# A change to a kernel

A Trainium2 kernel in raw Bass. Each change is traced through the code before it is run; then its result is given, and at the end why.

## The inputs

From the reference program:

~~~python
D_MODEL = 1024
BATCH = 1
SEQ = 512
DEPTH = 1
N_HEADS = 8
HEAD_DIM = 64
N_KV_GROUPS = 2
HEADS_PER_GROUP = N_HEADS // N_KV_GROUPS
ATTN_WIDTH = N_HEADS * HEAD_DIM
KV_WIDTH = N_KV_GROUPS * HEAD_DIM
CMP_BLOCK = 32
CMP_STRIDE = 16
CMP_HIDDEN = 128
SEL_BLOCK = 64
SEL_TOP = 16
WINDOW = 512
Q_CHUNK = 64
FORCE_BONUS = 1.0e4
NEG_INF = -1.0e30
CONV_CH = 512
CONV_WIDTH = 31
FFN_DIM = 2816
FFN_CONV_WIDTH = 3
NORM_EPS = 1e-6
IN_SIZES = (ATTN_WIDTH, KV_WIDTH, KV_WIDTH, KV_WIDTH, KV_WIDTH, KV_WIDTH, KV_WIDTH,
            3 * N_HEADS, 2 * CONV_CH, 2 * D_MODEL)
N_IN = sum(IN_SIZES)
MIX_WIDTH = D_MODEL
ATTN_HEAD_DIM = 64
ATTN_WIDTH_2 = MIX_WIDTH // 2
ATTN_HEADS = ATTN_WIDTH_2 // ATTN_HEAD_DIM
ATTN_KV_HEADS = ATTN_HEADS // 4
ATTN_KV_WIDTH = ATTN_KV_HEADS * ATTN_HEAD_DIM
WINDOW_2 = 128
ATTN_BLOCK = 128
HGRN_KEY_DIM = 128
HGRN_WIDTH = MIX_WIDTH - ATTN_WIDTH_2
HGRN_HEADS = HGRN_WIDTH // HGRN_KEY_DIM
HGRN_VAL_DIM = HGRN_WIDTH // HGRN_HEADS
N_MOD = 6
def setup_inputs(seed=0):
    out = dict(first_inputs(seed))
    for name, value in second_inputs(seed + 1).items():
        if name != "x":
            out[name + "_2"] = value
    return out
def setup_inputs(seed=0):
    import zlib
    import numpy as np
    out = dict(_drawn_inputs(seed))
    spreads = {}
    factors = {'cmp_pe_k': 8.0,
     'cmp_pe_v': 2.763,
     'conv_dw_b': 3.592,
     'conv_ln_g': 2.725,
     'conv_ln_b': 7.485,
     'ffn_dw_b': 3.975,
     'mix_norm_g_2': 4.079,
     'b_in_2': 3.925,
     'attn_sinks_2': 64.0,
     'attn_out_g_2': 23.265,
     'hgrn_lb_logits_2': 8.0,
     'hgrn_out_g_2': 7.863,
     'ffn_norm_g_2': 3.659,
     'conv_b_2': 26.377}
    for name, (base, spread) in spreads.items():
        noise = np.random.default_rng([zlib.crc32(name.encode()), seed]).standard_normal(out[name].shape)
        drawn = base * np.exp(spread * noise) if base else spread * noise
        out[name] = __import__('jax').numpy.asarray(drawn.astype(out[name].dtype))
    for name, factor in factors.items():
        out[name] = (out[name] * factor).astype(out[name].dtype)
    return out
~~~

## The kernel

This version passes the check below. Parts that the changes do not touch are left out, as marked.

~~~python
import numpy as np
import concourse.bass as bass
from concourse import mybir
from contextlib import ExitStack
F32 = mybir.dt.float32
F32R = mybir.dt.float32r
I32 = mybir.dt.int32
U8 = mybir.dt.uint8
ALU = mybir.AluOpType
ACT = mybir.ActivationFunctionType
AX = mybir.AxisListType
P = 128
D = 1024
T = 512
KD = D // P
QT = T // P
HEADS = 8
DH = 64
PAIRS = HEADS // 2
CMP_BLOCK, CMP_STRIDE = 32, 16
NCMP = (T - CMP_BLOCK) // CMP_STRIDE + 1
# ... lines 22 to 24 left out
FFN = 2816
FT = FFN // P
# ... lines 27 to 31 left out
HG = 4
NMOD = 6
LEVELS = [1, 2, 4, 8, 16, 32, 64]
S_CMP, S_Q, S_K, S_V, S_U, S_MERGE = 0, 2, 6, 8, 10, 18
# ... lines 36 to 42 stand in the diff
CHUNKS += [(b, (2 * c, 2 * c + 1), n) for n, b in enumerate(ALL[:-1]) for c in range(2)]
CHUNKS += [(256, (h,), len(ALL) - 1) for h in range(HG)]
# ... lines 45 to 50 stand in the diff
    return j + EARLY_CHUNKS if 0 <= j < len(CHUNKS) - EARLY_CHUNKS else None
def off_chunk_at(j):
# ... lines 53 to 58 left out
def small_rows():
    sizes = [("norm1_g", 8), ("norm2_g", 8), ("final_g", 8), ("mix_norm_g_2", 8), ("ffn_norm_g_2", 8),
# ... lines 61 to 67 stand in the diff
        where[name] = (at, n)
        at += n
    return where, at
def evacuations():
    bank, freed = {}, {}
    count = {"act": 0, "dve": 0}
    def out(s, who):
        count[who] += 1
        freed[s] = (who, count[who])
# ... lines 77 to 86 left out
    for s in range(S_END):
# ... lines 88 to 95 left out
        elif s < S_DOWN:
            out(s, "dve")
# ... lines 98 to 111 stand in the diff
            out(s, "dve")
        elif (s - S_DOWN2) % 6 >= 4:
            out(s, "dve")
    return bank, freed
def build(nc, a, out):
    where, n_small = small_rows()
    BANK, FREED = evacuations()
    NSM = (n_small + P - 1) // P
    ctx = ExitStack()
    with ctx:
        base = (nc.sbuf_base + 63) // 64 * 64
        end = nc.sbuf_usable_end
        offset = [base]
        def sb(name, shape, dtype=F32, at=None):
            size = int(np.prod(shape[1:])) * (1 if dtype == U8 else 4)
            if at is None:
                at = offset[0]
                offset[0] += (size + 31) // 32 * 32
            assert at + size <= end, (name, at, size, end)
            return nc.alloc_sbuf_tensor_at(name, list(shape), dtype, offset=at)
        def sem(name):
            return nc.alloc_semaphore(name)
        raw = [sb(f"raw{i}", [P, 2048]) for i in range(2)]
        w_hi = [sb(f"w_hi{i}", [P, 8, P], F32R) for i in range(4)]
        w_lo = [sb(f"w_lo{i}", [P, 8, P], F32R) for i in range(4)]
        xT = sb("xT", [P, KD, T])
        h_at = offset[0]
        h_hi = sb("h_hi", [P, KD, T], F32R)
        h_lo = sb("h_lo", [P, KD, T], F32R)
        ident = sb("ident", [P, P])
        ones = sb("ones", [P, P])
# ... lines 143 to 145 left out
        sq = sb("sq", [P, 2, T])
        hn = sb("hn", [P, 2, T])
        mod = sb("mod", [P, NMOD * KD])
        gain2 = sb("gain2", [P, 2, KD])
        cond = sb("cond", [P, KD])
# ... lines 151 to 155 left out
        gates = sb("gates", [P, QT, 24])
# ... lines 157 to 159 left out
        vN = sb("vN", [P, 2, QT, P])
        mg_at = offset[0]
        mg = sb("mg", [P, 2 * KD, T])
        w1 = [sb(f"w1_{n}", [P, CMP_BLOCK, P], at=mg_at + n * 16384) for n in range(2)]
# ... lines 164 to 168 left out
        wg_hi = sb("wg_hi", [P, KD, 24], F32R, at=acc_at + 5120)
        wg_lo = sb("wg_lo", [P, KD, 24], F32R, at=acc_at + 6144)
# ... lines 171 to 176 left out
        hc = sb("hc", [P, 3, 2, 2, 32])
# ... lines 178 to 184 left out
        blk = sb("blk", [P, 2, CMP_BLOCK, NCMP], at=sc_at + 8192)
# ... lines 186 to 194 left out
        top1 = offset[0]
        offset[0] = G0
        g_hi = sb("g_hi", [P, FT, T], F32R)
# ... lines 198 to 206 stand in the diff
        v2N = sb("v2N", [P, QT, P])
        hq = sb("hq", [P, HG, T])
# ... lines 209 to 213 left out
        iN = sb("iN", [P, QT, T])
        qd = sb("qd", [P, HG, T // 2])
        kd = sb("kd", [P, HG, T])
# ... lines 217 to 229 stand in the diff
        ps = [nc.alloc_psum_tensor(f"ps{i}", [P, 512], F32) for i in range(8)]
        raw_in = [sem(f"raw_in{i}") for i in range(2)]
# ... lines 232 to 238 stand in the diff
        squared, summed, rooted, inverted = sem("squared"), sem("summed"), sem("rooted"), sem("inverted")
        normed, n_hi, n_lo = sem("normed"), sem("n_hi"), sem("n_lo")
        blocks_ready, hid_done, hid_copied, gelu_parts, gelu_done = (
            sem("blocks_ready"), sem("hid_done"), sem("hid_copied"), sem("gelu_parts"), sem("gelu_done"))
        cmp_kv_done, cmp_kv_copied = sem("cmp_kv_done"), sem("cmp_kv_copied")
        wg_split_hi, wg_split, gate_done, gate_ready = sem("wg_split_hi"), sem("wg_split"), sem("gate_done"), sem("gate_ready")
        sig_ready, cbias_ready = sem("sig_ready"), sem("cbias_ready")
# ... lines 246 to 249 left out
        pc_copied, ps_copied, pw_copied = sem("pc_copied"), sem("ps_copied"), sem("pw_copied")
        pv_done, o_copied = sem("pv_done"), sem("o_copied")
        tap_done, ln_sum, ln_centred, ln_sq, ln_sqsum, ln_root, ln_norm, cv_ready, cv_hi_done, cv_lo_done = (
            sem("tap_done"), sem("ln_sum"), sem("ln_centred"), sem("ln_sq"), sem("ln_sqsum"), sem("ln_root"),
            sem("ln_norm"), sem("cv_ready"), sem("cv_hi_done"), sem("cv_lo_done"))
        att_hi_done, att_lo_done, gate_sig = sem("att_hi_done"), sem("att_lo_done"), sem("gate_sig")
        merged, m_hi, m_lo = sem("merged"), sem("m_hi"), sem("m_lo")
# ... lines 257 to 263 stand in the diff
            sem("f_ready"), sem("k_scaled"), sem("q_scaled"), sem("chunk_done"), sem("lvl_done"),
            sem("sel_done"), sem("off_copied"), sem("f_merged"), sem("g_merged"))
        setup2 = sem("setup2")
# ... lines 267 to 269 left out
        n2_sq, n2_sum, n2_root, n2_norm, n2_hi, n2_lo = (
            sem("n2_sq"), sem("n2_sum"), sem("n2_root"), sem("n2_norm"), sem("n2_hi"), sem("n2_lo"))
        av_done, av_copied, r_sq, r_sum, r_var, r_inv, r_root, r_norm, r_hi, r_lo, gate2_silu = (
            sem("av_done"), sem("av_copied"), sem("r_sq"), sem("r_sum"), sem("r_var"), sem("r_inv"), sem("r_root"),
# ... lines 274 to 279 stand in the diff
            return sm[:, at + i:at + i + n] if isinstance(i, int) else sm[:, bass.ds(i + at, n)]
        def k_tiles(w, rows_from, nk, c0, n=2 * P):
            return w[rows_from:rows_from + nk * P, bass.ds(c0, n)].rearrange("(k p) n -> p k n", p=P)
        def standard(w, c0, u, nk=KD, r0=0):
# ... lines 284 to 289 left out
        def paired_rows(w, c0, u, nk_dst=PAIRS, more=None):
# ... lines 291 to 351 left out
        def wait_bank(eng, s, shift=0):
            prev = max((t for t in range(s) if BANK[t] == BANK[s] and t in FREED), default=None)
            if prev is not None:
                who, n = FREED[prev]
                eng.wait_ge(freed[who], n + shift)
# ... lines 357 to 367 left out
        ITEMS = [(i, g, t) for i in range(PAIRS) for g in range(2) for t in range(QT)]
        NI = len(ITEMS)
        FIRST_KEYS = [max(0, t - 1) for t in range(QT)]
        def small_dmas(pool):
# ... lines 372 to 387 left out
                put(name, a[name].rearrange("(r c) -> r c", c=P))
# ... lines 389 to 395 stand in the diff
                put("attn_out_g_2", as_rows(a["attn_out_g_2"][:, g * 256:(g + 1) * 256], DH), g * DH, (g + 1) * DH)
                put("pe_k", a["cmp_pe_k"][0], g * DH, (g + 1) * DH)
# ... lines 398 to 400 left out
        def tables2(pool, link):
            pool.wait_ge(tile_done, S_FH)
            link(pool.memset(dist2[:, :], 0.0))
            link(pool.affine_select(out=dist2[:, :], in_=dist2[:, :], compare_op=ALU.is_ge, fill=MASKED,
                                    base=P, pattern=[[-1, 2 * P]], channel_multiplier=1))
            link(pool.affine_select(out=dist2[:, :], in_=dist2[:, :], compare_op=ALU.is_ge, fill=MASKED,
                                    base=-1, pattern=[[1, 2 * P]], channel_multiplier=-1))
# ... lines 408 to 431 stand in the diff
        def hgrn_pool(pool, lo):
            s = S_Q2
            pool.wait_ge(f_ready, 2 * HG)
# ... lines 435 to 455 left out
        def _(sp):
            for t in range(QT):
                sp.dma_start(x_in[:, t, :], a["x"][0, t * P:(t + 1) * P, :]).then_inc(x_loaded, 16)
            def unit(n):
                if n >= 2:
                    sp.wait_ge(lo_done, 2 * n - 2)
                for dst, src in LOADS[n]:
                    sp.dma_start(dst, src).then_inc(raw_in[n % 2], 16)
            unit(0)
            unit(1)
            for n, w in enumerate(("cmp_k_w1", "cmp_v_w1")):
# ... lines 467 to 504 stand in the diff
            with sp.Fori(0, FT // 2) as i:
                for half in range(2):
                    n = u0 + half
                    sp.wait_ge(lo_done, i * 4 + (2 * n - 2))
# ... lines 509 to 520 left out
            def link(ins):
                chain[0] += 1
                ins.then_inc(pool_chain, 1)
                pool.wait_ge(pool_chain, chain[0])
# ... lines 525 to 567 left out
        def _(act):
            chain = [0]
            def link(ins):
                chain[0] += 1
                ins.then_inc(act_chain, 1)
                act.wait_ge(act_chain, chain[0])
# ... lines 574 to 584 left out
            def evac(s, dst, func=ACT.Copy, src=None, **kw):
                act.wait_ge(tile_done, s + 1)
                act.activation(dst, ps[BANK[s]][:, :] if src is None else src, func, **kw).then_inc(freed["act"], 1)
# ... lines 588 to 623 left out
            for s in range(S_CMP, S_U):
# ... lines 625 to 627 left out
                if s < S_K:
                    evac(s, qT[:, s - S_Q, :], scale=-SCALE)
# ... lines 630 to 646 stand in the diff
                    act.activation(sgt[j % 2], ps[BANK[s]][:, :], ACT.Sigmoid).then_inc(freed["act"], 1)
# ... lines 648 to 754 left out
            def act_down(s0, norm):
                for n in range(25):
                    if n >= 5 and n % 6 in (5, 0):
                        square(norm, (n - 5) // 6 * 2 + (n % 6 == 0))
                    if n < 24:
# ... lines 760 to 787 stand in the diff
                    L = P if t == 0 else 2 * P
# ... lines 789 to 803 left out
                if c is not None:
# ... lines 805 to 810 left out
                    else:
                        dst, src = off[:, heads[0], 256:768], bank[:, :]
                    act.activation(dst, src, ACT.Copy).then_inc(off_copied, 1)
                hd = av_at(j - 1)
                if hd is not None:
# ... lines 816 to 821 stand in the diff
                n = gh_at(j)
                if n is not None:
# ... lines 824 to 862 left out
        def _(dve):
            chain = [0]
            def link(ins):
                chain[0] += 1
                ins.then_inc(dve_chain, 1)
                dve.wait_ge(dve_chain, chain[0])
# ... lines 869 to 915 left out
            for n in range(2):
# ... lines 917 to 919 left out
                for half in range(2):
                    b = blk[:, n, half * 16:(half + 1) * 16, :]
                    tok = src[:, half * 16:half * 16 + NCMP * CMP_STRIDE].rearrange("p (m i) -> p i m", i=CMP_STRIDE)
# ... lines 923 to 934 stand in the diff
            def glu(n):
                s = S_U + n // 2 * 4 + n % 2
                dve.wait_ge(freed["act"], FREED[s + 2][1])
# ... lines 938 to 946 left out
            for g in range(2):
# ... lines 948 to 953 left out
                link(dve.tensor_reduce(low, x, AX.X, ALU.min))
                dve.tensor_tensor(x, x, low.unsqueeze(2).to_broadcast([P, 16, NCMP]), ALU.subtract).then_inc(cx_ready, 1)
# ... lines 956 to 962 stand in the diff
                                       gc, ALU.mult))
                link(dve.tensor_tensor(x, x, r.unsqueeze(2).to_broadcast([P, 16, NCMP]), ALU.mult))
# ... lines 965 to 1046 left out
            for m in range(KD + 1):
                if m < KD:
# ... lines 1049 to 1053 left out
                    dve.wait_ge(freed["dve"], FREED[s][1])
                    dve.tensor_tensor(mg[:, m, :], mg[:, m, :], mg[:, KD + m, :], ALU.add).then_inc(merged, 1)
                if m:
# ... lines 1057 to 1066 stand in the diff
                wide = FT if second else 2 * FT
                per = 2 if second else 4
                dve.sem_inc(g_lo_done, 2)
                with dve.Fori(0, FT // 2) as i:
                    for j in range(4):
# ... lines 1072 to 1082 left out
                        dve.scalar_tensor_tensor(out=u[:, t, 1:T], in0=src[:, 0:T - 1], scalar=col(wname, m + wide),
                                                 in1=u[:, t, 1:T], op0=ALU.mult, op1=ALU.add).then_inc(tap1_done, 1)
# ... lines 1085 to 1090 stand in the diff
                            dve.sem_inc(prod_done, 1)
                        else:
# ... lines 1093 to 1095 left out
                    for t in range(2):
                        k = i * 2 + t
                        dve.wait_ge(g_hi_done, i * 2 + (second * FT + t + 1))
# ... lines 1099 to 1114 stand in the diff
                dve.wait_ge(freed["act"], FREED[S_FH + h][1])
                dve.tensor_scalar(hf[:, h, :], hf[:, h, :], lower[:, 3, h:h + 1], lower[:, 2, h:h + 1],
# ... lines 1117 to 1130 stand in the diff
                if n:
                    dve.wait_ge(lvl_done, n)
                dst = qd[:, :, :].rearrange("p h t -> p (h t)").rearrange("p (m c) -> p m c", c=b)
# ... lines 1134 to 1143 left out
            def take_scores(c):
                kind, heads, n = CHUNKS[c]
                if n is not None and kind > 64:
# ... lines 1147 to 1159 stand in the diff
                if nxt is not None and nxt != CHUNKS[c][2]:
                    if nxt:
                        merge_decays(nxt - 1)
# ... lines 1163 to 1171 stand in the diff
                    h = i + 4 * g
                    L = P if t == 0 else 2 * P
# ... lines 1174 to 1207 left out
                dve.scalar_tensor_tensor(out=q2T[:, i, :], in0=q2T[:, i, :], scalar=col("attn_out_g_2", i),
                                         in1=rstd[:, :], op0=ALU.mult, op1=ALU.mult).then_inc(n2_norm, 1)
# ... lines 1210 to 1235 left out
        def _(pe):
            def split_product(out_ap, w, wl, x, xl, first, last):
                pe.matmul(out_ap, w, x, start=first, stop=False)
                pe.matmul(out_ap, w, xl, start=False, stop=False)
                return pe.matmul(out_ap, wl, x, start=False, stop=last)
            def tile(s, x, xl, k0=0, first=True, last=True, part=(0, None), ready=None, signal=True):
                nk = DEPTH_OF[s]
                lo_k, hi_k = part[0], nk if part[1] is None else part[1]
                if lo_k == 0:
                    pe.wait_ge(lo_done, s + 1)
                    if first:
                        wait_bank(pe, s)
                for k in range(lo_k, hi_k):
                    if ready is not None:
                        pe.wait_ge(ready[0], ready[1] + k0 + k + 1)
                    ins = split_product(ps[BANK[s]][:, :], w_hi[s % 4][:, k, :], w_lo[s % 4][:, k, :],
# ... lines 1252 to 1266 stand in the diff
            def norm_sums(n):
# ... lines 1268 to 1282 left out
            pe.wait_ge(x_copied, KD)
# ... lines 1284 to 1307 stand in the diff
                    for g in range(2):
# ... lines 1309 to 1314 left out
                if s == S_U + 3:
                    pe.wait_ge(cmp_kv_copied, 1)
                    pe.wait_ge(freed["act"], FREED[S_U - 1][1])
                    for g in range(2):
                        for t in range(QT):
                            for i in range(PAIRS):
                                n = (t * PAIRS + i) * 32
                                ins = pe.matmul(ps[4 + g][:, n:n + NCMP], qT[g * DH:(g + 1) * DH, i, t * P:(t + 1) * P],
# ... lines 1323 to 1329 stand in the diff
                    i, g, t = ITEMS[j]
# ... lines 1331 to 1373 left out
            for c in range(CC):
                pe.wait_ge(ln_sq, c + 1)
                pe.matmul(ps[5][:, :], ones[:, :], sq[:, c % 2, :], start=c == 0, stop=c == CC - 1).then_inc(ln_sqsum, 1)
            for s in range(S_ATTN + 1, S_CONV):
                tile(s, att_hi, att_lo)
# ... lines 1379 to 1398 stand in the diff
                with pe.Fori(0, FT // 2) as i:
                    for j in range(4):
                        s = s0 + j
                        pe.wait_ge(lo_done, i * 4 + (s + 1))
                        pe.wait_ge(freed["dve"], i * 4 + (FREED[s][1] - 4))
                        for k in range(KD):
# ... lines 1405 to 1412 stand in the diff
                for n in range(24):
                    k0, nk = PARTS[n // 2 % 3]
                    if n >= 6 and n % 6 in (0, 1):
                        norm_sum(norm, (n // 6 - 1) * 2 + n % 6)
# ... lines 1417 to 1430 stand in the diff
                if c >= 2:
                    if c - 2 < N_SEL:
                        pe.wait_ge(sel_done, c - 1)
# ... lines 1434 to 1458 left out
                if c + 1 == len(CHUNKS) or CHUNKS[c + 1][2] != n:
# ... lines 1460 to 1472 stand in the diff
                    L = P if t == 0 else 2 * P
# ... lines 1474 to 1566 left out
~~~

## The check

Each version is built for the chip and then run in the instruction-level simulator with its race detector on. The run must end, and the outputs must be finite and agree with the reference within bounds. A version can fail by a data race, a semaphore race, a deadlock, NaN or inf, wrong values, a read of memory that it has not written, or a refusal by the build. The simulator fills memory that was never written with NaN and refuses most reads of bytes that still belong to an earlier tile.

## Change 1, to the kernel above

~~~diff
--- before.py
+++ after.py
@@ -36,7 +36,8 @@
 S_ATTN, S_CONV, S_OUT, S_UP, S_DOWN = 34, 42, 50, 58, 102
 S_FH, S_QH, S_IH, S_Q2, S_KV2, S_GH = 126, 130, 134, 138, 142, 144
 S_OUT2, S_UP2, S_DOWN2, S_END = 148, 156, 200, 224
-ADA_EARLY = 4
+ADA_EARLY = 6
+ADA_UP = FT
 ALL = LEVELS + [128, 256]
 GELU_C = 0.7978845608028654
 CHUNKS = [(1, (h,), None) for h in range(HG)]
@@ -45,6 +46,7 @@
 N_SEL = HG + 2 * len(LEVELS)
 CHUNK_BANK = [3, 7]
 R_BANK = 1
+V_BANK = [2, 4, 2, 4, 5]
 OFF_AT = {(0, 1): 0, (2, 3): 128, (0, 2): 256, (0, 3): 384, (1, 2): 512, (1, 3): 640}
 EARLY_CHUNKS = S_GH - S_Q2
 def chunk_at(j):
@@ -61,7 +63,7 @@
              ("final_norm_g_2", 8), ("c_2", 8), ("conv_dw_b", 4), ("conv_ln_g", 4), ("conv_ln_b", 4),
              ("ada_b_2", 48), ("hgrn_out_g_2", 4), ("hgrn_lb_logits_2", 8), ("conv_dw_w", 124),
              ("ffn_dw_w", 132), ("ffn_dw_b", 44), ("conv_w_2", 66), ("conv_b_2", 22),
-             ("bq", 4), ("attn_out_g_2", 4), ("bk", 1), ("bqh", 4), ("bfh", 4), ("bgh", 4),
+             ("bq", 4), ("attn_out_g_2", 4), ("bk", 1), ("bv", 1), ("bqh", 4), ("bfh", 4), ("bih", 4), ("bgh", 4),
              ("pe_k", 32), ("pe_v", 32)]
     at, where = 0, {}
     for name, n in sizes:
@@ -98,14 +100,6 @@
         elif s < S_FH:
             if (s - S_DOWN) % 6 >= 4:
                 out(s, "dve")
-        elif s < S_IH:
-            out(s, "act")
-        elif s < S_Q2:
-            out(s, "dve")
-        elif s < S_KV2 + 1:
-            out(s, "act")
-        elif s < S_GH:
-            out(s, "dve")
         elif s < S_OUT2:
             out(s, "act")
         elif s < S_DOWN2:
@@ -198,9 +192,10 @@
         g_lo = sb("g_lo", [P, FT, T], F32R)
         ada_at = offset[0]
         ada = [sb(f"ada{n}", [P, KD, P], at=ada_at + 4096 * n) for n in range(2)]
+        ada_sum = [sb(f"ada_sum{n}", [P, P], at=ada_at + 8192 + 512 * n) for n in range(2)]
         ua = sq
         uv = hn
-        assert max(top1, ada_at + 8192) <= end
+        assert max(top1, ada_at + 9216) <= end
         offset[0] = G0
         q2T = sb("q2T", [P, PAIRS, T])
         k2T = sb("k2T", [P, T])
@@ -217,13 +212,12 @@
         hs = sb("hs", [P, HG, T])
         off_at = offset[0]
         off = sb("off", [P, HG, 768])
-        mask = sb("mask", [P, len(LEVELS), T], U8)
-        eye8 = sb("eye8", [P, T], U8)
+        mask = sb("mask", [P, len(LEVELS), DH], U8)
+        eye8 = sb("eye8", [P, P], U8)
         dist2 = sb("dist2", [P, 2 * P])
-        brow = sb("brow", [P, 640])
         sc2 = sb("sc2", [P, 2, 2 * P])
         pT2 = sb("pT2", [P, 2, 2 * P])
-        msk_f = sb("msk_f", [P, T], at=off_at)
+        msk_f = sb("msk_f", [P, P], at=off_at)
         assert offset[0] <= end, (offset[0], end)
         offset[0] = G0
         y_out = sb("y_out", [P, QT, D])
@@ -232,7 +226,7 @@
         hi_done, lo_done, tile_done = sem("hi_done"), sem("lo_done"), sem("tile_done")
         freed = {"act": sem("freed_by_act"), "dve": sem("freed_by_dve")}
         x_loaded, small_loaded, w1_loaded, wg_loaded = sem("x_loaded"), sem("small_loaded"), sem("w1_loaded"), sem("wg_loaded")
-        misc_loaded, brow_loaded = sem("misc_loaded"), sem("brow_loaded")
+        misc_loaded = sem("misc_loaded")
         consts = sem("consts")
         x_turned, x_copied = sem("x_turned"), sem("x_copied")
         small_turned, small_ready = sem("small_turned"), sem("small_ready")
@@ -257,7 +251,7 @@
         biased, tap1_done, silu_done, prod_done, g_hi_done, g_lo_done = (
             sem("biased"), sem("tap1_done"), sem("silu_done"), sem("prod_done"), sem("g_hi_done"), sem("g_lo_done"))
         ada_in = [sem(f"ada_in{i}") for i in range(2)]
-        ada_done, ada_ready, cond_ready, mod_ready = sem("ada_done"), sem("ada_ready"), sem("cond_ready"), sem("mod_ready")
+        ada_scaled, ada_summed, ada_done, cond_ready = sem("ada_scaled"), sem("ada_summed"), sem("ada_done"), sem("cond_ready")
         x2_ready = sem("x2_ready")
         lb_max, lb_exp, lb_ready = sem("lb_max"), sem("lb_exp"), sem("lb_ready")
         f_ready, k_scaled, q_scaled, chunk_done, lvl_done, sel_done, off_copied, f_merged, g_merged = (
@@ -274,6 +268,9 @@
             sem("r_norm"), sem("r_hi"), sem("r_lo"), sem("gate2_silu"))
         y_ready, y_turned, stored = sem("y_ready"), sem("y_turned"), sem("stored")
         y_copied = [sem("y_copied_act"), sem("y_copied_dve")]
+        v_turned, v_copied, hid_rows, hid_turned, sig_turned = (
+            sem("v_turned"), sem("v_copied"), sem("hid_rows"), sem("hid_turned"), sem("sig_turned"))
+        values_turned, values_copied = sem("values_turned"), sem("values_copied")
         act_chain, dve_chain, pool_chain = sem("act_chain"), sem("dve_chain"), sem("pool_chain")
         def col(name, i=0, n=1):
             at = where[name][0]
@@ -389,7 +386,8 @@
             for name in ("conv_dw_w", "ffn_dw_w", "conv_w_2"):
                 put(name, as_rows(a[name][0], P))
             b = a["b_in_2"]
-            for name, c0, c1 in (("bk", 512, 640), ("bqh", 768, 1280), ("bfh", 1280, 1792), ("bgh", 2304, 2816)):
+            for name, c0, c1 in (("bk", 512, 640), ("bv", 640, 768), ("bqh", 768, 1280), ("bfh", 1280, 1792),
+                                 ("bih", 1792, 2304), ("bgh", 2304, 2816)):
                 put(name, as_rows(b[:, c0:c1], P))
             for g in range(2):
                 put("bq", as_rows(b[:, g * 256:(g + 1) * 256], DH), g * DH, (g + 1) * DH)
@@ -408,24 +406,19 @@
             link(pool.memset(hg[:, :, :], 1.0))
             link(pool.memset(kd[:, :, :], 0.0))
             link(pool.memset(hs[:, :, :], 0.0))
-            rep = T // P
-            def as_mask(dst, n):
-                link(pool.tensor_copy(dst, msk_f[:, 0:n]))
             link(pool.memset(msk_f[:, :], 0.0))
-            link(pool.affine_select(out=msk_f[:, :].rearrange("p (r c) -> p r c", r=rep),
-                                    in_=msk_f[:, :].rearrange("p (r c) -> p r c", r=rep),
-                                    compare_op=ALU.not_equal, fill=1.0, base=0, pattern=[[0, rep], [-1, P]],
-                                    channel_multiplier=1))
-            as_mask(eye8[:, :], T)
+            link(pool.affine_select(out=msk_f[:, :], in_=msk_f[:, :], compare_op=ALU.not_equal, fill=1.0, base=0,
+                                    pattern=[[-1, P]], channel_multiplier=1))
+            link(pool.tensor_copy(eye8[:, :], msk_f[:, :]))
             for n, b in enumerate(LEVELS):
                 nb = P // (2 * b)
-                v = msk_f[:, :].rearrange("p (r m c) -> p r m c", r=8, m=nb)
-                link(pool.memset(msk_f[:, :], 1.0))
+                v = msk_f[:, 0:DH].rearrange("p (m c) -> p m c", m=nb)
+                link(pool.memset(msk_f[:, 0:DH], 1.0))
                 link(pool.affine_select(out=v, in_=v, compare_op=ALU.is_ge, fill=0.0, base=0,
-                                        pattern=[[0, 8], [-2 * b, nb], [0, b]], channel_multiplier=1))
+                                        pattern=[[-2 * b, nb], [0, b]], channel_multiplier=1))
                 link(pool.affine_select(out=v, in_=v, compare_op=ALU.is_ge, fill=0.0, base=b - 1,
-                                        pattern=[[0, 8], [2 * b, nb], [0, b]], channel_multiplier=-1))
-                as_mask(mask[:, n, :], T)
+                                        pattern=[[2 * b, nb], [0, b]], channel_multiplier=-1))
+                link(pool.tensor_copy(mask[:, n, :], msk_f[:, 0:DH]))
             pool.memset(msk_f[:, 0:1], 0.0).then_inc(setup2, 1)
         def pairs_of(x, b):
             return x[:, :, :].rearrange("p h t -> p (h t)").rearrange("p (m e c) -> p m e c", e=2, c=b)
@@ -467,38 +460,42 @@
                 for g in range(2):
                     sp.dma_start(w1[n][g * DH:(g + 1) * DH, :, :],
                                  a[w][0].rearrange("(i d) n -> d i n", d=DH)).then_inc(w1_loaded, 16)
-            last = S_OUT // 2
-            for n in range(2, last):
+            def ada_load(n, c0=None, count=None):
+                if n >= 2:
+                    sp.wait_ge(ada_summed, n - 1 if count is None else count)
+                sp.dma_start(ada[n % 2][:, :, :],
+                             k_tiles(a["ada_w_2"][0], 0, KD, n * P if c0 is None else c0, P)).then_inc(ada_in[n % 2], 16)
+            for n in range(2, S_OUT // 2 + 1):
                 unit(n)
-            def ada_load(n, count=None, c0=None):
-                if count is None:
-                    if n >= 2:
-                        sp.wait_ge(ada_done, n - 1)
-                    c0 = n * P
-                else:
-                    sp.wait_ge(ada_done, count)
-                sp.dma_start(ada[n % 2][:, :, :], k_tiles(a["ada_w_2"][0], 0, KD, c0, P)).then_inc(ada_in[n % 2], 16)
-            for n in range(S_OUT // 2, S_UP // 2):
+            sp.wait_ge(tile_done, S_CONV)
+            for n in range(2):
+                ada_load(n)
+            for n in range(S_OUT // 2 + 1, S_OUT // 2 + 4):
                 unit(n)
-            sp.wait_ge(m_lo, KD)
+            for n in range(3):
+                ada_load(2 * n + 2)
+                unit(S_UP // 2 + n)
+                ada_load(2 * n + 3)
+            unit(S_UP // 2 + 3)
             w = a["ffn_w_up"][0]
-            u0 = S_UP // 2
-            for n in range(2):
-                ada_load(2 * n)
-                ada_load(2 * n + 1)
-                unit(u0 + 2 * n)
-                unit(u0 + 2 * n + 1)
             with sp.Fori(0, FT // 2 - 2) as i:
                 for half in range(2):
-                    for n in ((0, 1, 2), (3,))[half]:
-                        ada_load(n, i * 4 + (ADA_EARLY + n - 1), i * (4 * P) + (ADA_EARLY + n) * P)
-                    n = u0 + 4 + half
+                    n = S_UP // 2 + 4 + half
                     sp.wait_ge(lo_done, i * 4 + (2 * n - 2))
                     sp.dma_start(raw[n % 2][:, :].rearrange("p (k n) -> p k n", k=KD),
                                  k_tiles(w, 0, KD, i * 256 + (512 + half * FFN))).then_inc(raw_in[n % 2], 16)
-            for n in range(NMOD * KD - 8, NMOD * KD):
-                ada_load(n)
-            for n in range(S_DOWN // 2, S_UP2 // 2):
+                    n = ADA_EARLY + 2 + half
+                    ada_load(n, i * 256 + n * P, i * 2 + (n - 1))
+            n = ADA_EARLY + ADA_UP - 2
+            for m in range(4):
+                unit(S_DOWN // 2 + m)
+                ada_load(n + m)
+            for m in range(24):
+                if m % 2:
+                    unit((S_DOWN + 7 + m) // 2)
+                if n + 4 + m < NMOD * KD:
+                    ada_load(n + 4 + m)
+            for n in range((S_FH + 8) // 2, S_UP2 // 2):
                 unit(n)
             w = a["w_up_2"][0]
             u0 = S_UP2 // 2
@@ -630,17 +627,22 @@
                 elif s < S_V:
                     evac(s, kT[:, s - S_K, :])
                 else:
-                    evac(s, vN[:, s - S_V, :, :].rearrange("p t n -> p (t n)"))
-            act.wait_ge(gelu_parts, 1)
-            act.activation(hc[:, 1, :, :, 0:NCMP], hc[:, 1, :, :, 0:NCMP], ACT.Tanh).then_inc(gelu_done, 1)
+                    evac(s, sq[:, s - S_V, :])
             act.wait_ge(gate_done, 1)
-            act.activation(gates[:, :, :].rearrange("p t n -> p (t n)"), ps[2][:, 0:QT * 24],
-                           ACT.Sigmoid).then_inc(gate_ready, 1)
+            act.activation(hn[0:24, 0, :], ps[2][0:24, :], ACT.Sigmoid).then_inc(gate_ready, 1)
+            for n in range(2):
+                act.wait_ge(v_turned, n + 1)
+                act.activation(vN[:, n, :, :].rearrange("p t n -> p (t n)"), ps[6 + n][:, :], ACT.Copy).then_inc(v_copied, 1)
             for s in range(S_U, S_MERGE):
                 hi(s + 4)
                 n = s - S_U
                 if n % 4 >= 2:
                     j = n // 4 * 2 + n % 2
+                    if j == 0:
+                        act.wait_ge(gelu_parts, 1)
+                        act.activation(hc[:, 1, :, :, 0:NCMP], hc[:, 1, :, :, 0:NCMP], ACT.Tanh).then_inc(gelu_done, 1)
+                        act.wait_ge(sig_turned, 1)
+                        act.wait_ge(hid_turned, 1)
                     if j >= 2:
                         act.wait_ge(freed["dve"], FREED[S_U + (n // 4 - 1) * 4 + n % 2][1])
                     act.wait_ge(tile_done, s + 1)
@@ -760,28 +762,29 @@
                         hi(s0 + n + 4)
             ffn_act(S_UP, 0)
             act_down(S_DOWN, 2)
-            act.wait_ge(tile_done, S_FH)
-            for c0, c1, at in ((640, 768, 0), (1792, 2304, P)):
-                act.dma_start(brow[:, at:at + c1 - c0],
-                              a["b_in_2"][:, c0:c1].to_broadcast([P, c1 - c0])).then_inc(brow_loaded, 16)
             root(2)
             for k in range(KD):
                 square(3, k)
             root(3)
             norm_hi(3)
+            def stage_values(n, s, bias, c):
+                if n >= 2:
+                    act.wait_ge(values_turned, n - 1)
+                evac(s, sq[:, n % 2, :], ACT.Identity, bias=col(bias, c))
             for s in range(S_FH, S_GH):
                 hi(s + 4)
-                bank = ps[BANK[s]][:, :]
                 if s < S_QH:
                     evac(s, hf[:, s - S_FH, :], ACT.Sigmoid, bias=col("bfh", s - S_FH))
                 elif s < S_IH:
                     evac(s, hq[:, s - S_QH, :], ACT.Silu, bias=col("bqh", s - S_QH))
                 elif s < S_Q2:
-                    pass
+                    stage_values(s - S_IH, s, "bih", s - S_IH)
                 elif s < S_KV2:
                     evac(s, q2T[:, s - S_Q2, :], ACT.Identity, scale=-SCALE, bias=nq_bias[:, s - S_Q2:s - S_Q2 + 1])
                 elif s == S_KV2:
                     evac(s, k2T[:, :], ACT.Identity, bias=col("bk"))
+                else:
+                    stage_values(HG, s, "bv", 0)
             for j in range(NI + 2):
                 if j < NI:
                     i, g, t = ITEMS[j]
@@ -816,6 +819,7 @@
                     act.wait_ge(av_done, hd + 1)
                     act.activation(hq[:, hd, :], ps[CHUNK_BANK[hd % 2]][:, :], ACT.Copy).then_inc(av_copied, 1)
                     act.wait_ge(av_copied, hd + 1)
+                    act.wait_ge(values_turned, HG + 1)
                     if hd >= 2:
                         act.wait_ge(r_sum, hd - 1)
                     act.activation(sq[:, hd % 2, :], hq[:, hd, :], ACT.Square).then_inc(r_sq, 1)
@@ -923,12 +927,13 @@
                     ins = dve.tensor_tensor(b, tok, pe_v[:, half * 16:(half + 1) * 16].unsqueeze(2)
                                             .to_broadcast([P, 16, NCMP]), ALU.add)
                 ins.then_inc(freed["dve"], 1)
-            dve.wait_ge(hid_done, 2)
+            dve.wait_ge(hid_done, 1)
             H = lambda n: hc[:, n, :, :, 0:NCMP]
-            for g in range(2):
-                ins = dve.tensor_copy(hc[:, 0, :, g, 0:NCMP],
-                                      ps[3 + g][:, 0:64].rearrange("p (n m) -> p n m", n=2)[:, :, 0:NCMP])
-            link(ins)
+            dve.tensor_copy(hn[0:NCMP, 1, :], ps[3][0:NCMP, :]).then_inc(hid_rows, 1)
+            dve.wait_ge(sig_turned, 1)
+            dve.tensor_copy(gates[:, :, :].rearrange("p t n -> p (t n)"), ps[2][:, 0:QT * 24]).then_inc(sig_ready, 1)
+            dve.wait_ge(hid_turned, 1)
+            link(dve.tensor_copy(H(0), ps[4][:, 0:128].rearrange("p (n g m) -> p n g m", n=2, g=2)[:, :, :, 0:NCMP]))
             link(dve.tensor_tensor(H(1), H(0), H(0), ALU.mult))
             link(dve.tensor_scalar(H(1), H(1), 0.044715 * GELU_C, GELU_C, ALU.mult, ALU.add))
             dve.tensor_tensor(H(1), H(1), H(0), ALU.mult).then_inc(gelu_parts, 1)
@@ -956,7 +961,7 @@
                 dve.wait_ge(cexp_done, g + 1)
                 link(dve.tensor_reduce(low, x, AX.X, ALU.add))
                 link(dve.reciprocal(low, low))
-                dve.wait_ge(gate_ready, 1)
+                dve.wait_ge(sig_ready, 1)
                 r = stat[:, 48:64]
                 gc = gates[:, :, 12 * g:12 * g + 12].rearrange("p t (i c) -> p t i c", c=3)[:, :, :, 0]
                 link(dve.tensor_tensor(r.rearrange("p (t i) -> p t i", t=QT), low.rearrange("p (t i) -> p t i", t=QT),
@@ -1057,10 +1062,24 @@
                     dve.wait_ge(m_hi, m)
                     dve.tensor_tensor(h_lo[:, m - 1, :], mg[:, m - 1, :], h_hi[:, m - 1, :].bitcast(F32),
                                       ALU.subtract).then_inc(m_lo, 1)
+            def ada_reduce(n, loaded, i=None):
+                buf = n % 2
+                count = lambda v: v if i is None else i * 2 + v
+                dve.wait_ge(ada_in[buf], loaded)
+                dve.tensor_tensor(ada[buf][:, :, :], ada[buf][:, :, :],
+                                  cond[:, :].unsqueeze(2).to_broadcast([P, KD, P]), ALU.mult).then_inc(ada_scaled, 1)
+                dve.wait_ge(ada_scaled, count(n + 1))
+                if n >= 2:
+                    dve.wait_ge(ada_done, count(n - 1))
+                dve.tensor_reduce(ada_sum[buf][:, :], ada[buf][:, :, :].rearrange("p k n -> p n k"), AX.X,
+                                  ALU.add).then_inc(ada_summed, 1)
+            dve.wait_ge(cond_ready, 1)
             for k in range(KD):
                 s = S_OUT + k
                 dve.wait_ge(tile_done, s + 1)
                 dve.tensor_tensor(xT[:, k, :], ps[BANK[s]][:, :], xT[:, k, :], ALU.add).then_inc(freed["dve"], 1)
+                if k < ADA_EARLY:
+                    ada_reduce(k, 16 * (k // 2 + 1))
             norm(1, lambda k: col("norm2_g", k))
             def ffn_dve(s0, second):
                 wname = "conv_w_2" if second else "ffn_dw_w"
@@ -1085,6 +1104,8 @@
                         dve.wait_ge(tap1_done, n)
                         dve.scalar_tensor_tensor(out=u[:, t, 2:T], in0=src[:, 0:T - 2], scalar=col(wname, m),
                                                  in1=u[:, t, 2:T], op0=ALU.mult, op1=ALU.add).then_inc(freed["dve"], 1)
+                        if j == 1 and not second:
+                            ada_reduce(ADA_EARLY, i * 16 + 16 * (ADA_EARLY // 2 + 1), i)
                     for t in range(2):
                         if second:
                             dve.wait_ge(freed["dve"], i * 4 + (FREED[s0][1] + 2 + t))
@@ -1099,16 +1120,23 @@
                         dve.tensor_tensor(g_lo[:, bass.ds(k, 1), :].rearrange("p a n -> p (a n)"), uv[:, t, :],
                                           g_hi[:, bass.ds(k, 1), :].rearrange("p a n -> p (a n)").bitcast(F32),
                                           ALU.subtract).then_inc(g_lo_done, 1)
+                    if not second:
+                        ada_reduce(ADA_EARLY + 1, i * 16 + 16 * (ADA_EARLY // 2 + 1), i)
             ffn_dve(S_UP, 0)
+            for n in range(24):
+                if n % 6 >= 4:
+                    k = n // 6 * 2 + n % 2
+                    dve.wait_ge(tile_done, S_DOWN + n + 1)
+                    dve.tensor_tensor(xT[:, k, :], ps[BANK[S_DOWN + n]][:, :], xT[:, k, :],
+                                      ALU.add).then_inc(freed["dve"], 1)
+                m = ADA_EARLY + ADA_UP + n
+                if m < NMOD * KD:
+                    ada_reduce(m, 16 * (m // 2 + 1))
             dve.wait_ge(ada_done, NMOD * KD)
             link(dve.tensor_tensor(mod[:, :], ps[6][:, 0:NMOD * KD], col("ada_b_2", 0, NMOD * KD), ALU.add))
             for n, (name, c) in enumerate((("mix_norm_g_2", KD), ("ffn_norm_g_2", 4 * KD))):
                 link(dve.tensor_scalar(gain2[:, n, :], mod[:, c:c + KD], 1.0, None, ALU.add))
                 link(dve.tensor_tensor(gain2[:, n, :], gain2[:, n, :], col(name, 0, KD), ALU.mult))
-            for k in range(KD):
-                s = S_DOWN + k // 2 * 6 + 4 + k % 2
-                dve.wait_ge(tile_done, s + 1)
-                dve.tensor_tensor(xT[:, k, :], ps[BANK[s]][:, :], xT[:, k, :], ALU.add).then_inc(freed["dve"], 1)
             norm(2, lambda k: col("final_g", k))
             norm(3, lambda k: gain2[:, 0, k:k + 1], lambda k: mod[:, k:k + 1])
             for h in range(HG):
@@ -1117,14 +1145,11 @@
                                   ALU.mult, ALU.add).then_inc(f_ready, 1)
                 dve.wait_ge(f_ready, 2 * h + 1)
                 dve.tensor_scalar(hk[:, h, :], hf[:, h, :], -1.0, 1.0, ALU.mult, ALU.add).then_inc(f_ready, 1)
-            dve.wait_ge(brow_loaded, 32)
-            def biased_rows(s, dst, b0):
-                dve.wait_ge(tile_done, s + 1)
-                dve.tensor_tensor(dst, ps[BANK[s]][:, :].rearrange("p (t n) -> p t n", t=QT),
-                                  brow[:, b0:b0 + P].unsqueeze(1).to_broadcast([P, QT, P]),
-                                  ALU.add).then_inc(freed["dve"], 1)
-            for h in range(HG):
-                biased_rows(S_IH + h, iN[:, :, h * P:(h + 1) * P], P + h * P)
+            def take_values(n, dst):
+                dve.wait_ge(values_turned, n + 1)
+                dve.tensor_copy(dst, ps[V_BANK[n]][:, :].rearrange("p (t n) -> p t n", t=QT)).then_inc(values_copied, 1)
+            for h in range(HG - 1):
+                take_values(h, iN[:, :, h * P:(h + 1) * P])
             dve.wait_ge(freed["act"], FREED[S_QH + 3][1])
             def scale_queries(n):
                 b = ALL[n]
@@ -1147,13 +1172,18 @@
                     return
                 dve.wait_ge(chunk_done, c + 1)
                 if n is None:
-                    dve.copy_predicated(hs[:, heads[0], :], eye8[:, :], ps[CHUNK_BANK[c % 2]][:, :]).then_inc(sel_done, 1)
+                    in_tiles = lambda x: x.rearrange("p (t n) -> p t n", t=QT)
+                    dve.copy_predicated(in_tiles(hs[:, heads[0], :]), eye8[:, :].unsqueeze(1).to_broadcast([P, QT, P]),
+                                        in_tiles(ps[CHUNK_BANK[c % 2]][:, :])).then_inc(sel_done, 1)
                 else:
                     half = HG * T // (2 * kind) // 2
                     m0 = half * (heads[0] // 2)
-                    sel = lambda x: x.rearrange("p (m c) -> p m c", c=kind)
-                    dve.copy_predicated(pairs_of(hs, kind)[:, m0:m0 + half, 1, :], sel(mask[:, n, :]),
-                                        sel(ps[CHUNK_BANK[c % 2]][:, :])).then_inc(sel_done, 1)
+                    by_tile = lambda x: x.rearrange("p (r m) c -> p r m c", m=DH // kind)
+                    sel = mask[:, n, :].rearrange("p (m c) -> p m c", c=kind).unsqueeze(1)
+                    dve.copy_predicated(by_tile(pairs_of(hs, kind)[:, m0:m0 + half, 1, :]),
+                                        sel.to_broadcast([P, T // DH, DH // kind, kind]),
+                                        by_tile(ps[CHUNK_BANK[c % 2]][:, :].rearrange("p (m c) -> p m c", c=kind)))\
+                       .then_inc(sel_done, 1)
             def hgrn_step(c):
                 take_scores(c)
                 nxt = CHUNKS[c + 1][2] if c + 1 < len(CHUNKS) else None
@@ -1163,9 +1193,10 @@
                     scale_queries(nxt)
             dve.wait_ge(setup2, 1)
             for s in range(S_Q2, S_GH):
-                if s == S_KV2 + 1:
-                    biased_rows(s, v2N[:, :, :], 0)
+                if s == S_Q2:
+                    take_values(HG - 1, iN[:, :, (HG - 1) * P:HG * P])
                 hgrn_step(s - S_Q2)
+            take_values(HG, v2N[:, :, :])
             for j in range(NI + 1):
                 if j < NI:
                     i, g, t = ITEMS[j]
@@ -1252,15 +1283,6 @@
                                         x[:, k0 + k, :], xl[:, k0 + k, :], first and k == 0, last and k == nk - 1)
                 if hi_k == nk and signal:
                     ins.then_inc(tile_done, 1)
-            def rows_tile(s):
-                pe.wait_ge(lo_done, s + 1)
-                wait_bank(pe, s)
-                for t in range(QT):
-                    for k in range(KD):
-                        ins = split_product(ps[BANK[s]][:, t * P:(t + 1) * P], h_hi[:, k, t * P:(t + 1) * P],
-                                            h_lo[:, k, t * P:(t + 1) * P], w_hi[s % 4][:, k, :], w_lo[s % 4][:, k, :],
-                                            k == 0, k == KD - 1)
-                ins.then_inc(tile_done, 1)
             def norm_sum(n, k):
                 pe.wait_ge(squared, SQ_BASE[n] + k + 1)
                 pe.matmul(ps[7][:, :], ones[:, :], sq[:, k % 2, :], start=k == 0, stop=k == KD - 1).then_inc(summed, 1)
@@ -1284,24 +1306,40 @@
             for s in range(S_CMP, S_V):
                 tile(s, h_hi, h_lo, ready=(n_lo, 0) if s == 0 else None)
             for s in range(S_V, S_U):
-                rows_tile(s)
+                tile(s, h_hi, h_lo)
             pe.wait_ge(wg_split, 1)
-            for t in range(QT):
-                for k in range(KD):
-                    ins = split_product(ps[2][:, t * 24:(t + 1) * 24], h_hi[:, k, t * P:(t + 1) * P],
-                                        h_lo[:, k, t * P:(t + 1) * P], wg_hi[:, k, :], wg_lo[:, k, :],
-                                        k == 0, k == KD - 1)
+            for k in range(KD):
+                ins = split_product(ps[2][0:24, :], wg_hi[:, k, :], wg_lo[:, k, :], h_hi[:, k, :], h_lo[:, k, :],
+                                    k == 0, k == KD - 1)
             ins.then_inc(gate_done, 1)
+            for n in range(2):
+                pe.wait_ge(freed["act"], FREED[S_V + n][1])
+                for t in range(QT):
+                    ins = pe.transpose(ps[6 + n][:, t * P:(t + 1) * P], sq[:, n, t * P:(t + 1) * P], ident[:, :])
+                ins.then_inc(v_turned, 1)
             pe.wait_ge(w1_loaded, 64)
             pe.wait_ge(freed["dve"], FREED[1][1])
-            for g in range(2):
-                for n in range(2):
+            for n in range(2):
+                for g in range(2):
+                    at = (2 * n + g) * P
                     for m in range(CMP_BLOCK):
-                        ins = pe.matmul(ps[3 + g][:, n * 32:n * 32 + NCMP], w1[n][g * DH:(g + 1) * DH, m, :],
-                                        blk[g * DH:(g + 1) * DH, n, m, :], start=m == 0, stop=m == CMP_BLOCK - 1)
-                ins.then_inc(hid_done, 1)
+                        ins = pe.matmul(ps[3][0:NCMP, at:at + P], blk[g * DH:(g + 1) * DH, n, m, :],
+                                        w1[n][g * DH:(g + 1) * DH, m, :], start=m == 0, stop=m == CMP_BLOCK - 1)
+            ins.then_inc(hid_done, 1)
+            pe.wait_ge(gate_ready, 1)
+            for t in range(QT):
+                ins = pe.transpose(ps[2][:, t * 24:(t + 1) * 24], hn[0:24, 0, t * P:(t + 1) * P], ident[0:24, 0:24])
+            ins.then_inc(sig_turned, 1)
             for s in range(S_U, S_MERGE):
+                if s == S_U + 2:
+                    pe.wait_ge(v_copied, 2)
                 tile(s, h_hi, h_lo)
+                if s == S_U:
+                    pe.wait_ge(hid_rows, 1)
+                    for m in range(4):
+                        ins = pe.transpose(ps[4][:, m * 32:m * 32 + NCMP], hn[0:NCMP, 1, m * P:(m + 1) * P],
+                                           ident[0:NCMP, 0:NCMP])
+                    ins.then_inc(hid_turned, 1)
                 if s == S_U + 1:
                     pe.wait_ge(hid_copied, 1)
                     pe.wait_ge(misc_loaded, 48)
@@ -1323,7 +1361,7 @@
                                                 kcT[g * DH:(g + 1) * DH, 0:NCMP], start=True, stop=True)
                         ins.then_inc(cqk_done, 1)
             pe.wait_ge(cx_ready, 2)
-            pe.wait_ge(gate_ready, 1)
+            pe.wait_ge(sig_ready, 1)
             pe.wait_ge(freed["act"], FREED[S_MERGE - 1][1])
             for j in range(NI + 2):
                 if j < NI:
@@ -1379,20 +1417,17 @@
             for s in range(S_CONV, S_OUT):
                 tile(s, cv_hi, cv_lo, ready=(cv_lo_done, 0) if s == S_CONV else None)
             def ada_tile(n, buf, count):
-                pe.wait_ge(ada_in[buf], count)
-                for k in range(KD):
-                    ins = pe.matmul(ps[6][:, bass.ds(n, 1)] if not isinstance(n, int) else ps[6][:, n:n + 1],
-                                    ada[buf][:, k, :], cond[:, k:k + 1], start=k == 0, stop=k == KD - 1)
-                ins.then_inc(ada_done, 1)
+                pe.wait_ge(ada_summed, count)
+                pe.matmul(ps[6][:, bass.ds(n, 1)] if not isinstance(n, int) else ps[6][:, n:n + 1],
+                          ada_sum[buf][:, :], ones[:, 0:1], start=True, stop=True).then_inc(ada_done, 1)
             for s in range(S_OUT, S_UP):
                 tile(s, h_hi, h_lo, ready=(m_lo, 0) if s == S_OUT else None)
                 if s > S_OUT:
                     norm_sum(1, s - S_OUT - 1)
+                n = s - S_OUT - 2
+                if 0 <= n < ADA_EARLY - 1:
+                    ada_tile(n, n % 2, n + 1)
             norm_sum(1, KD - 1)
-            pe.wait_ge(cond_ready, 1)
-            pe.wait_ge(ps_copied, NI)
-            for n in range(ADA_EARLY):
-                ada_tile(n, n % 2, 16 * (n // 2 + 1))
             def ffn_pe(s0, norm):
                 for k in range(KD):
                     pe.wait_ge(n_lo, HN_BASE[norm] + k + 1)
@@ -1405,8 +1440,9 @@
                             ins = split_product(ps[BANK[s]][:, :], w_hi[s % 4][:, k, :], w_lo[s % 4][:, k, :],
                                                 h_hi[:, k, :], h_lo[:, k, :], k == 0, k == KD - 1)
                         ins.then_inc(tile_done, 1)
-                        if norm == 1:
-                            ada_tile(i * 4 + (ADA_EARLY + j), j % 2, i * 32 + 16 * ((ADA_EARLY + j) // 2 + 1))
+                        if norm == 1 and j % 2:
+                            n = ADA_EARLY - 1 + j // 2
+                            ada_tile(i * 2 + n, n % 2, i * 2 + (n + 1))
             ffn_pe(S_UP, 1)
             def down(s0, second):
                 norm = 5 if second else 2
@@ -1417,14 +1453,26 @@
                     s = s0 + n
                     tile(s, g_hi, g_lo, k0, first=n // 2 % 3 == 0, last=n // 2 % 3 == 2,
                          ready=(g_lo_done, second * (FT + 2) + 2) if n in (0, 2, 4) else None)
+                    m = ADA_EARLY + ADA_UP - 2 + n
+                    if not second and n and m < NMOD * KD:
+                        ada_tile(m, m % 2, m + 1)
                 for k in range(KD - 2, KD):
                     norm_sum(norm, k)
             down(S_DOWN, 0)
             norm_sums(3)
             for s in range(S_FH, S_IH):
                 tile(s, h_hi, h_lo, ready=(n_lo, HN_BASE[3]) if s == S_FH else None)
-            for s in range(S_IH, S_Q2):
-                rows_tile(s)
+            def turn_values(n):
+                pe.wait_ge(freed["act"], FREED[S_IH + n if n < HG else S_KV2 + 1][1])
+                if n >= 2:
+                    pe.wait_ge(values_copied, n - 1)
+                for t in range(QT):
+                    ins = pe.transpose(ps[V_BANK[n]][:, t * P:(t + 1) * P], sq[:, n % 2, t * P:(t + 1) * P], ident[:, :])
+                ins.then_inc(values_turned, 1)
+            for n in range(HG):
+                tile(S_IH + n, h_hi, h_lo)
+                if n:
+                    turn_values(n - 1)
             def chunk(c):
                 kind, heads, n = CHUNKS[c]
                 bank = ps[CHUNK_BANK[c % 2]]
@@ -1460,13 +1508,12 @@
                     pe.wait_ge(chunk_done, c + 1)
                     pe.sem_inc(lvl_done, 1)
             for s in range(S_Q2, S_GH):
-                if s <= S_KV2:
-                    tile(s, h_hi, h_lo)
-                else:
-                    rows_tile(s)
+                tile(s, h_hi, h_lo)
+                if s == S_Q2:
+                    turn_values(HG - 1)
                 chunk(s - S_Q2)
-            pe.wait_ge(freed["act"], FREED[S_KV2][1])
-            pe.wait_ge(freed["dve"], FREED[S_KV2 + 1][1])
+            turn_values(HG)
+            pe.wait_ge(values_copied, HG + 1)
             for j in range(NI + 2):
                 if j < NI:
                     i, g, t = ITEMS[j]
~~~

### Trace

**Step 1. Hunks in order.**
- Constants: `ADA_EARLY` 4 to 6; `ADA_UP = FT` (22); `V_BANK = [2, 4, 2, 4, 5]`; small rows gain `bv` (1) and `bih` (4).
- `evacuations`: S_FH to S_OUT2 all go to "act".
- SBUF: `ada_sum` adds 1024 bytes after `ada`; `mask`, `eye8`, `msk_f` shrink; `brow` goes.
- Semaphores: `brow_loaded`, `mod_ready`, `ada_ready` go; `ada_scaled`, `ada_summed`, `v_turned`, `v_copied`, `hid_rows`, `hid_turned`, `sig_turned`, `values_*` come.
- Pool: compact masks.
- SP: new ada load schedule.
- ACT: V staged in `sq`; the sigmoid goes to `hn[0:24, 0, :]`; the gelu Tanh moves inside the S_U loop; `stage_values` is new.
- DVE: hidden rows through `hn`, gates copied from ps[2], `ada_reduce`, `take_values`, broadcast masks.
- PE: `rows_tile` becomes `tile` plus transposes; gate and hidden products are swapped; `ada_tile` is one matmul.

**Step 2. Small rows and space.** The printed sizes before the change sum to 601, now 606; both give NSM = 5. The ada area grows by 1024 bytes under an assert. G0 and `top1` rest on omitted lines, so no total can be formed.

**Step 3. ada load indices.** SP loads 0, 1, then 2..7 in three trips, then the Fori has 9 trips: i=0 gives 8, 9; i=4 gives 16, 17; i=8 gives 24, 25. Then 26..29 and 30..47. That makes 48 loads with no gap. The loop wait is `i * 2 + (n - 1)`: 7 for load 8, which means reduce 6 is finished, the last reader of buffer 0. DVE waits `i * 16 + 64` on both buffers: loads 6 and 7 are the fourth in each, 16*4 = 64. The counts agree.

**Step 4. ada_tile indices.** At S_OUT+2..+6, n = 0..4. In the up loop, j=1 gives 5+2i and j=3 gives 6+2i; the last trip, i=10, gives 25 and 26. In `down`, m = 27..47. Does PE block DVE? Reduce 6+2i waits `ada_done` at 5+2i, supplied at j=3 of the previous trip. Reduce 7+2i waits 6+2i, supplied at j=1 of the same trip. PE at j=3 needs `ada_summed` 7+2i, met by the DVE reduce at j=1. There is no cycle. Multiply to reduce in place is fenced by `ada_scaled`; `ada_sum` reuse is fenced by `ada_done`. Summing over k on DVE and over partitions by `ones` gives the same column, if `ones` holds 1.0 (its fill is omitted).

**Step 5. Early ada loads over older tensors.** They now start at `tile_done >= S_CONV`, not `m_lo`. What lies at `ada_at` in the first layout is on omitted lines; this stays open.

**Step 6. V and gate path.** ACT writes `sq[:, 0..1, :]`, PE waits `freed["act"]` and transposes into ps[6], ps[7]; ACT copies to vN after `v_turned`. The gate matmul writes ps[2][0:24]; ACT reads it and increments `gate_ready`; PE transposes back into ps[2] only after that wait. DVE reads after `sig_turned`. Ordered. The transpose operands are F32 with 24 and 31 partitions and matching identity corners, so the operands look legal.

**Step 7. Hidden layout.** PE writes ps[3][0:31] at column (2n+g)*128. Four transposes place block m = 2n+g at ps[4] column 32m. DVE views that as `(n g m)`, matching `hc[:, 0, n, g, m]`. Values agree.

**Step 8. Can the moved Tanh still be reached?** S_U is 10. On PE the loop runs:
- s=10: `tile(10)`, wait `hid_rows`, four transposes, `hid_turned`.
- s=11: `tile(11)`, then `pe.wait_ge(hid_copied, 1)`.
- s=12: wait `v_copied`, then `tile(12)`.

So tile 12 is not issued before `hid_copied`. The increment of `hid_copied` is on omitted DVE lines. The printed DVE code gives only chain increments and then `gelu_parts`, and PE waits `hid_copied` before the compressed K/V product, which consumes the hidden layer after the gelu. The printed `gelu_done` increment is the Tanh's, so the finished hidden values, and `hid_copied` with them, must follow ACT's Tanh.

**Step 9. ACT at the same place.**
- s=10: `hi(14)`; n=0, `n % 4 >= 2` false.
- s=11: `hi(15)`; n=1, false.
- s=12: `hi(16)` first; only then j = 0 and `act.wait_ge(gelu_parts, 1)`, Tanh, `gelu_done`.

What does `hi(16)` need? Its body is omitted, but its target is `w_hi[16 % 4]` = `w_hi[0]`, and `tile` reads `w_hi[s % 4]`: tile 12 reads `w_hi[12 % 4]` = `w_hi[0]`. There are four buffers, so the split for tile 16 must wait for tile 12, that is `tile_done >= 13`. Without that wait the base version would overwrite weights under PE. The similar calls at s=10 and 11 need tiles 10 and 11, both issued before the block.

**Step 10. Close the chain.** PE stands before tile 12 with `tile_done` = 12, waiting for `hid_copied`. DVE waits for the Tanh result. ACT stands in `hi(16)`, waiting for `tile_done` 13, with the Tanh behind it in its own in-order stream. The Trainium skill's PSUM page says the ScalarE queue is strict FIFO, so the Tanh cannot overtake. Before the change the Tanh stood before the loop, behind no wait on tile 12. The cycle is ACT, PE, DVE, ACT, and no other increment breaks it: `tile_done` comes only from PE. It does not depend on timing.

**Step 11. Remaining places.** `sgt` writes wait for `sig_turned` and `hid_turned`, consistent with staging in `hn`. `stage_values` reuses `sq` after `values_turned` n-1, right for two slots. `take_values` and `turn_values`: turn 2 waits `values_copied` 1, for ps[2]. DVE takes 0..2 before the chunk loop, 3 after PE's S_Q2 turn, 4 at the end. PE's `turn_values(HG)` waits `values_copied` 3, met. Masks: every level pattern repeats within 64 columns in (m, c), since the odd halves of a 128-token tile fill 64; the broadcast over 8 reproduces 512 columns.

**Step 12. Weighing.** The chain of steps 8 to 10 is met early and on every schedule. It rests on two omitted bodies, each pinned by what buffer reuse and data flow demand. The unseen overlay at `ada_at` and the space total are only possible faults; a space refusal would come first at build, but nothing printed shows it. The forecast is a hang with ACT, PE and DVE waiting on each other at tile 12.

Verdict before the run: it deadlocks (chance of passing: 10 in 100).

### Result

The version failed with a data race.

~~~text
PsumBankConflict: PSUM bank conflict (core 0): PE WRITE(ps3) and the earlier PE WRITE(ps3) both use PSUM bank 3, partitions 0-31, and nothing orders them: the earlier instruction is PE instruction #349 and engine PE is only synchronized with PE instructions through #285. PSUM collision: two Tensor Engine matmuls from different row tiles (stationary operands at SBUF partitions 0 and 64, tiling mode 64x32) write the same PSUM bank quadrant (partitions 0-30 and 0-30) without ordering. The PE array runs different row tiles of one tiling mode concurrently; on trn2 this is NRT error 1004 (PSUM_COLLISION) at 4 or more fp32 columns per matmul and silently wrong sums at 1-2 columns.
Prior Instruction I-5102 :  PE Matmult out=[dt.float32@ps3_set:[[512, 31], [1, 128]]] in=[dt.float32@w1_0_81_set+3968:[[4096, 64], [1, 128]], dt.float32@blk_102_set+961:[[1984, 64], [1, 31]]] start_tensor_calc=False stop_tensor_calc=True tile_size=(64, 32) tile_position=(0, 0) 
Current Instruction I-5103 :  PE Matmult out=[dt.float32@ps3_set+128:[[512, 31], [1, 128]]] in=[dt.float32@w1_0_81_set+262144:[[4096, 64], [1, 128]], dt.float32@blk_102_set+126976:[[1984, 64], [1, 31]]] start_tensor_calc=True stop_tensor_calc=False tile_size=(64, 32) tile_position=(64, 0) 
~~~

## Trying a fix

The message names two PE writes to ps3, partitions 0-30: I-5102, column 0, operands at partition 0, and I-5103, column 128, operands at partition 64. They end n=0, g=0 and begin n=0, g=1: the new `pe.matmul(ps[3][0:NCMP, at:at + P]` sends both row tiles to one bank quadrant with no wait between. The base used `ps[3 + g]`. A repair can use one bank per row tile; restoring `ps[3 + g]` avoids extra PE waits, and DVE gathers both banks into `hn`. No other printed added product alternates row tiles within a bank. The patch also mends steps 8 to 10: the Tanh stands behind `hi(16)`, which likely needs tile 12, held behind `hid_copied`. Moving it ahead of that call breaks the likely cycle.

~~~diff
--- before.py
+++ after.py
@@ -635,13 +635,13 @@
                 act.activation(vN[:, n, :, :].rearrange("p t n -> p (t n)"), ps[6 + n][:, :], ACT.Copy).then_inc(v_copied, 1)
             for s in range(S_U, S_MERGE):
+                if s == S_U + 2:
+                    act.wait_ge(gelu_parts, 1)
+                    act.activation(hc[:, 1, :, :, 0:NCMP], hc[:, 1, :, :, 0:NCMP], ACT.Tanh).then_inc(gelu_done, 1)
+                    act.wait_ge(sig_turned, 1)
+                    act.wait_ge(hid_turned, 1)
                 hi(s + 4)
                 n = s - S_U
                 if n % 4 >= 2:
                     j = n // 4 * 2 + n % 2
-                    if j == 0:
-                        act.wait_ge(gelu_parts, 1)
-                        act.activation(hc[:, 1, :, :, 0:NCMP], hc[:, 1, :, :, 0:NCMP], ACT.Tanh).then_inc(gelu_done, 1)
-                        act.wait_ge(sig_turned, 1)
-                        act.wait_ge(hid_turned, 1)
                     if j >= 2:
                         act.wait_ge(freed["dve"], FREED[S_U + (n // 4 - 1) * 4 + n % 2][1])
@@ -930,5 +930,8 @@
             dve.wait_ge(hid_done, 1)
             H = lambda n: hc[:, n, :, :, 0:NCMP]
-            dve.tensor_copy(hn[0:NCMP, 1, :], ps[3][0:NCMP, :]).then_inc(hid_rows, 1)
+            for g in range(2):
+                ins = dve.tensor_copy(hn[0:NCMP, 1, :].rearrange("p (n g m) -> p n g m", n=2, g=2)[:, :, g, :],
+                                      ps[3 + g][0:NCMP, 0:2 * P].rearrange("p (n m) -> p n m", n=2))
+            ins.then_inc(hid_rows, 1)
             dve.wait_ge(sig_turned, 1)
             dve.tensor_copy(gates[:, :, :].rearrange("p t n -> p (t n)"), ps[2][:, 0:QT * 24]).then_inc(sig_ready, 1)
@@ -1322,7 +1325,7 @@
             for n in range(2):
                 for g in range(2):
-                    at = (2 * n + g) * P
+                    at = n * P
                     for m in range(CMP_BLOCK):
-                        ins = pe.matmul(ps[3][0:NCMP, at:at + P], blk[g * DH:(g + 1) * DH, n, m, :],
+                        ins = pe.matmul(ps[3 + g][0:NCMP, at:at + P], blk[g * DH:(g + 1) * DH, n, m, :],
                                         w1[n][g * DH:(g + 1) * DH, m, :], start=m == 0, stop=m == CMP_BLOCK - 1)
             ins.then_inc(hid_done, 1)
~~~

Each bank now receives one row tile, and the later transposes into ps[4] follow `hid_rows`, which follows both DVE reads. Blocks stay at 2n+g in `hn`, so the values keep their places. `gelu_parts` needs only tile 10 and the turned rows, so the Tanh can run before `hi(16)`. No count or space changes. The early `ada` loads over unseen overlays, and the many new waits further on, may still hide another fault; a pass is somewhat likelier than not. Chance of passing: 62 in 100.

The patched version passed the check.

The run confirms that the check accepts the split banks together with the moved Tanh; the patched version was not run on a chip. It cures the collision, gives up only the single DVE copy and keeps the new layout. The Tanh move rests on left-out lines and was not tested alone. A wait between the row tiles would also do.

## Why change 1 failed

The deciding rule is in the message and in the Trainium skill's PSUM page: different row tiles may not access one PSUM bank at the same time. Program order on PE does not separate them, and disjoint columns do not help. Before the change each `g` had its own bank. A chip would be harmed: the skill page measures error 1004 at 4 or more fp32 columns, and here there are 128.

The trace in hindsight. Step 7 is where the fault was missed, although what it says of the layout is true. It closed with "Values agree" and did not ask whether matmuls from two row tiles may write one bank. The slices `g * DH:(g + 1) * DH` beside the single bank showed it.

Step 12 ranked the hang first. The hidden product is issued before tile S_U, so the collision precedes the stall placed at tile 12.

The hang of steps 8 to 10 was not reached by the failing run. It is likely real: the PE wait on `hid_copied` before tile 12 is printed, but the body of `hi` and the increment of `hid_copied` are not. The patched version puts the Tanh ahead of `hi(16)`, so its pass neither proves nor refutes the hang.

To carry over. When a change swaps matmul operands or repacks outputs, list for each matmul the start partition of its contraction slice and its PSUM bank. Two row tiles of one tiling mode (here partitions 0 and 64) may not write one bank × quadrant without a wait or an explicit drain between them, even at disjoint columns.
